# A change to a kernel

A Trainium2 kernel in raw Bass. Each change is traced through the code before it is run; then its result is given, and at the end why.

## The inputs

From the reference program:

~~~python
D_MODEL = 1024
BATCH = 1
SEQ = 256
DEPTH = 2
HEAD_DIM = 64
MIX_WIDTH = D_MODEL
N_HEADS_A = (MIX_WIDTH // 2) // (2 * HEAD_DIM)
DV_A = 2 * HEAD_DIM
N_HEADS_B = (MIX_WIDTH // 2) // HEAD_DIM
DILATED_PATTERNS = ((128, 1), (512, 4), (2048, 16))
N_HEADS_C = (MIX_WIDTH // 2) // HEAD_DIM
MOBA_BLOCK = 256
MOBA_TOPK = 3
MOBA_Q_CHUNK = 16
N_HEADS_D = (MIX_WIDTH // 2) // HEAD_DIM
FORGET_BIAS_INIT = 4.0
Q_BLOCK = 128
NUM_BUCKETS = 32
MAX_DISTANCE = 128
N_BIAS_HEADS = max(N_HEADS_A + N_HEADS_B, N_HEADS_C)
D_FF = -(-8 * D_MODEL // (3 * 256)) * 256
LN_EPS = 1e-5
DEEPNORM_ALPHA = (2 * DEPTH) ** 0.25
DEEPNORM_BETA = (8 * DEPTH) ** -0.25
ATTN_SCALE = HEAD_DIM ** -0.5
AB_SIZES = [N_HEADS_A * 2 * HEAD_DIM, N_HEADS_A * 2 * HEAD_DIM, N_HEADS_A * DV_A,
            N_HEADS_B * HEAD_DIM, N_HEADS_B * HEAD_DIM, N_HEADS_B * HEAD_DIM]
CD_SIZES = [N_HEADS_C * HEAD_DIM] * 3 + [N_HEADS_D * HEAD_DIM] * 3 + [N_HEADS_D]
IN_AB = sum(AB_SIZES)
NA_KH = 8
def setup_inputs(seed=0):
    out = dict(first_inputs(seed))
    for name, value in second_inputs(seed + 1).items():
        if name != "x":
            out[name + "_2"] = value
    return out
def setup_inputs(seed=0):
    import zlib
    import numpy as np
    out = dict(_drawn_inputs(seed))
    spreads = {}
    factors = {'b_ada': 3.955,
     'diff_subln_g': 8.0,
     'forget_b': 32.056,
     'b_ada_2': 2.797,
     'norm_g_2': 8.0,
     'qk_norm_g_2': 8.0,
     'na_rpb_2': 8.0,
     'wa_sink_2': 8.0}
    for name, (base, spread) in spreads.items():
        noise = np.random.default_rng([zlib.crc32(name.encode()), seed]).standard_normal(out[name].shape)
        drawn = base * np.exp(spread * noise) if base else spread * noise
        out[name] = jnp.asarray(drawn.astype(out[name].dtype))
    for name, factor in factors.items():
        out[name] = (out[name] * factor).astype(out[name].dtype)
    return out
~~~

## The kernel

This version passes the check below. Parts that the changes do not touch are left out, as marked.

~~~python
from contextlib import ExitStack
import numpy as np
import concourse.bass as bass
from concourse import mybir
F32 = mybir.dt.float32
F32R = mybir.dt.float32r
ALU = mybir.AluOpType
ACT = mybir.ActivationFunctionType
AX = mybir.AxisListType
P = 128
D = 1024
NT = D // P
T = 256
# ... lines 14 to 17 left out
CW = 256
KC = 8
PIECE = 2
SPLIT = 4
RAW = 4
# ... lines 23 to 32 left out
def shape_constants():
# ... lines 34 to 40 left out
    for kv in range(2):
        m = np.zeros((P, P), f)
        m[kv * HD + np.arange(P) % HD, np.arange(P)] = 1
        c[f"dup{kv}"] = m
# ... lines 45 to 77 left out
class Tally:
    def __init__(self, sem, credit=0):
        self.sem, self.total, self.credit = sem, credit, credit
    def take(self, n):
        at = self.total
        self.total += n
        return at
class At:
    def __init__(self, reg, u, unroll, n):
        self.reg, self.u, self.unroll, self.n = reg, u, unroll, n
    def __call__(self, f):
        first = f(self.u)
        if self.reg is None:
            return first
        steps = [f(self.u + self.unroll * k) for k in range(self.n)]
        by = steps[1] - steps[0]
        assert all(b - a == by for a, b in zip(steps, steps[1:])), steps
        return self.reg * by + first if by else first
def each(eng, lo, hi, unroll, body, chain=None, links=0):
    n = (hi - lo) // unroll
    if n < 2:
        for s in range(lo, hi):
            body(At(None, s, 1, 1))
        return
    with eng.Fori(0, n) as reg:
        if chain:
            chain.enter(reg, links)
        for u in range(unroll):
            body(At(reg, lo + u, unroll, n))
        if chain:
            chain.leave(n)
    for s in range(lo + n * unroll, hi):
        body(At(None, s, 1, 1))
class Chain:
    def __init__(self, eng, sem):
        self.eng, self.sem, self.k, self.reg, self.per = eng, sem, 0, None, 0
    def enter(self, reg, per):
        self.reg, self.per, self.start = reg, per, self.k
    def leave(self, n):
        assert self.k - self.start == self.per, (self.k - self.start, self.per)
        self.k, self.reg = self.start + n * self.per, None
    def link(self, ins):
        self.k += 1
        ins.then_inc(self.sem, 1)
        self.eng.wait_ge(self.sem, self.reg * self.per + self.k if self.reg is not None else self.k)
class Chunk:
    def __init__(self, n, kind, weight, k0, kt, c0, cw, order):
        self.n, self.kind, self.weight = n, kind, weight
        self.k0, self.kt, self.c0, self.cw, self.order = k0, kt, c0, cw, order
        self.pieces = []
class Piece:
    def __init__(self, g, chunk, k0, kt):
        self.g, self.chunk, self.k0, self.kt = g, chunk, k0, kt
class Stage:
    def __init__(self, kind, *, a_out=None, ada=None, bias=None, bias_in=None, chunks=None, diff=None,
                 first=None, gain=None, gain_b=None, gate=None, groups=None, h_wait=None, half=None, hidden=None,
                 hi=None, host=None, items=None, koff=None, ktile=None, last_ln=None, layer=None, hosted=None,
                 mm=None, n=None, name=None, nblk=None, normed=None, o_wait=None, out=None, pairs=None,
                 q_in=None, qoff=None, qtile=None, ready=None, rmm=None, ro=None, root=None, rows=None, sums=None, scale=None,
                 shift=None, silu=None, sink=None, sq=None, steps=None, take=None, unroll=None, vblk=None,
                 vcol=None, vrow=None, vw=None, what=None, x=None, x_out=None, a32=None):
        self.kind, self.a_out, self.ada, self.bias, self.bias_in = kind, a_out, ada, bias, bias_in
        self.chunks, self.diff, self.first, self.gain, self.gain_b = chunks, diff, first, gain, gain_b
        self.gate, self.groups, self.h_wait, self.half, self.hidden = gate, groups, h_wait, half, hidden
        self.hi, self.host, self.items, self.koff, self.ktile = hi, host, items, koff, ktile
        self.last_ln, self.layer, self.hosted, self.mm, self.n = last_ln, layer, hosted, mm, n
        self.name, self.nblk, self.normed, self.o_wait, self.out = name, nblk, normed, o_wait, out
        self.pairs, self.q_in, self.qoff, self.qtile, self.ready = pairs, q_in, qoff, qtile, ready
        self.rmm, self.ro, self.root, self.rows, self.sums, self.scale = rmm, ro, root, rows, sums, scale
        self.shift, self.silu, self.sink, self.sq, self.steps = shift, silu, sink, sq, steps
        self.take, self.unroll, self.vblk, self.vcol, self.vrow = take, unroll, vblk, vcol, vrow
        self.vw, self.what, self.x, self.x_out, self.a32 = vw, what, x, x_out, a32
class Group:
    def __init__(self, n, tally, done):
        self.n, self.tally, self.done = n, tally, done
class Item:
    def __init__(self, what, chunk, grp, host, n):
        self.what, self.chunk, self.grp, self.host, self.n = what, chunk, grp, host, n
class Rows:
# ... lines 157 to 164 stand in the diff
        _build(nc, ctx, a, c, out)
def _build(nc, ctx, a, c, out):
    def sem(name):
        return ctx.enter_context(nc.semaphore(name))
    def sb(name, shape, dt=F32):
        return ctx.enter_context(nc.sbuf_tensor(name, shape, dt))
    X = sb("X", [P, NT, 2 * T])
    HH = sb("H_hi", [P, NT, 2 * T], F32R)
    HL = sb("H_lo", [P, NT, 2 * T], F32R)
    RAWS = sb("raw_weights", [P, RAW, KC * CW])
    WH = sb("weight_hi", [P, SPLIT, PIECE * CW], F32R)
    WL = sb("weight_lo", [P, SPLIT, PIECE * CW], F32R)
# ... lines 177 to 192 left out
    ACC = sb("ada_partial", [P, 2, 2, CW])
# ... lines 194 to 204 left out
    def region(name, shape, dt=F32, at=None):
        size = 4 * int(np.prod(shape[1:]))
        if at is None:
# ... lines 208 to 254 left out
    landed = [sem(f"chunk_landed{i}") for i in range(RAW)]
# ... lines 256 to 290 left out
    W = {"ada": [a["w_ada"][0], a["w_ada"][1], a["w_ada_2"][0], a["w_ada_2"][1]]}
    counts = {"a": 0, "f": 0}
    def view(w):
        return w.rearrange("(t p) n -> p t n", p=P)
    def chunk(kind, w, k0, kt, c0, cw=CW, order=None):
        ch = Chunk(len(CHUNKS), kind, w, k0, kt, c0, cw, order)
        CHUNKS.append(ch)
        if kind == "g":
            for k in range(0, kt, PIECE):
                pc = Piece(len(PIECES), ch, k, min(PIECE, kt - k))
                PIECES.append(pc)
                ch.pieces.append(pc)
        else:
            ch.raw_order = counts[kind]
            counts[kind] += 1
        return ch
    def group(engine):
        tally = ev_act if engine == "act" else ev_dve
        g = Group(n=len(GROUPS), tally=tally, done=tally.take(1) + 1)
        GROUPS.append(g)
        return g
    ada_at = {"m": 0, "c": 0}
    ADA_CHUNKS = [24, 24, 36, 36]
    def ada_chunk():
        m, k = ada_at["m"], ada_at["c"]
        ch = chunk("a", view(W["ada"][m]), 0, KC, CW * k, order=(m, k))
        ADA.append(ch)
        ada_at["c"] += 1
        if ada_at["c"] == ADA_CHUNKS[m]:
            ada_at.update(m=m + 1, c=0)
        return ch
    PLAN = []
    state = {"q_in": 0, "normed": None}
    def add(kind, **k):
        now = dict(h_wait=h_ready.total, o_wait=o_done.total, a_out=len(ADA), x=x_ready.total,
                   bias_in=bias_in.total, last_ln=False)
        PLAN.append(Stage(kind, **{**now, **k}))
        return PLAN[-1]
    def ada_run(n):
        add("ada", chunks=[ada_chunk() for _ in range(n)])
    def mod(kind, ada, shift, scale, n, gain=None, gain_b=None, last_ln=False):
        s = add(kind, ada=ada, shift=shift, scale=scale, n=n, gain=gain, gain_b=gain_b, last_ln=last_ln)
# ... lines 333 to 336 left out
            if kind == "ln":
                s.mean, s.cen = mean_mm.take(1), centred.take(8)
        if kind == "ln":
            s.x_out = x_ready.take(1)
        if not last_ln:
            s.src = mod_src.take(8) if kind != "mod" else None
            s.hi, s.t2, s.h = (t.take(8) for t in (mod_hi, mod_t2, h_ready))
    def ffn(w_in, w_out, n, ada, gate, half, hosted, first):
# ... lines 345 to 378 stand in the diff
        state.update(q_in=st.done, normed=None)
    def attention(name, pairs, unroll, **k):
        s = add("attn", name=name, pairs=pairs, unroll=unroll, **state, **k)
        s.tper = 2 if s.diff else 4
        s.units, s.bias_in = 4 * pairs, bias_in.total
        s.q, s.v = q_staged.take(pairs), v_staged.take(pairs)
        s.sc, s.mx, s.ex = scores.take(s.units), nmax.take(s.units), exp_done.take(s.units)
        s.sk = sink_done.take(s.units) if s.sink else None
# ... lines 387 to 391 left out
                  bias=bias, out=lambda p: out_tile + p)
    def t5(h0):
        def bias(p, hh, qt):
            return "bias", T * (h0(p, hh)) + (P if qt == 0 else 0), P * (qt + 1)
        return bias
    add("setup")
    ada_run(8)
    mod("mod", 0, 0, 1, T)
# ... lines 400 to 436 stand in the diff
            root=qn_root.take(1), out=qn_out.take(13), rmm=rope_mm.take(7), ro=rope_out.take(7),
            q_in=state["q_in"], bias_in=bias_in.total)
        state["normed"] = (qn_out.total, rope_out.total)
        two = dict(diff=False, nblk=lambda qt: 4, qoff=0, koff=0, vblk=0, vrow=640)
        attention("neighbourhood", 4, 1, sink=None, qtile=lambda p: p, ktile=lambda p: p,
                  vcol=lambda p: P * p, vw=P,
                  bias=lambda p, hh, qt: ("bias", 512 * (2 * p + hh) + T * qt, T), out=lambda p: p, **two)
        attention("window", 4, 2, sink=(lambda p, hh: 8 * l + 2 * p + hh) if l == 0 else
                  (lambda p, hh: 8 + 2 * p + hh), qtile=lambda p: 4 + p, ktile=lambda p: 5 + p // 2,
                  vcol=lambda p: 512 + HD * (p // 2), vw=HD,
                  bias=lambda p, hh, qt: ("window", qt, T), out=lambda p: 4 + p, **two)
        if not last:
            one = dict(diff=False, nblk=lambda qt: 2, qoff=T, koff=T, vblk=2, vrow=640, bias=None)
            attention("context_a", 4, 1, sink=None, qtile=lambda p: p, ktile=lambda p: p,
                      vcol=lambda p: P * p, vw=P, out=lambda p: p, **one)
            attention("context_b", 4, 2, sink=lambda p, hh: 2 * p + hh, qtile=lambda p: 4 + p,
# ... lines 453 to 459 stand in the diff
    assert len(ADA) == sum(ADA_CHUNKS), len(ADA)
    for s, after in zip(PLAN, PLAN[1:] + [None]):
        s.hosted = after.a_out if after else len(ADA)
    def raw_ap(n, kt, cw):
        return RAWS[:, n % RAW, 0:kt * cw].rearrange("p (t n) -> p t n", t=kt)
    def wait_landed(eng, at, f):
        eng.wait_ge(landed[f(at.u).n % RAW], at(lambda s: 16 * (f(s).n // RAW + 1)))
    def wait_slot(eng, at, f):
        if f(at.u).n < RAW:
            return
        before = lambda s: CHUNKS[f(s).n - RAW]
        if before(at.u).kind == "g":
            eng.wait_ge(lo_done, at(lambda s: before(s).pieces[-1].g + 1))
# ... lines 473 to 478 stand in the diff
        eng.sem_inc(count, 1)
    block = ctx.enter_context(nc.Block())
    @block.sync
    def _(sp):
        def load(at, f):
            ch = f(at.u)
            wait_slot(sp, at, f)
            src = ch.weight[:, ch.k0:ch.k0 + ch.kt, bass.ds(at(lambda s: f(s).c0), ch.cw)]
            sp.dma_start(raw_ap(ch.n, ch.kt, ch.cw), src).then_inc(landed[ch.n % RAW], 16)
# ... lines 488 to 508 stand in the diff
                    load_one(ch)
            elif s.kind == "qkv":
                for it in s.items:
                    load_one(it.chunk)
                    if it.host:
                        load_one(it.host)
            elif s.kind == "ffn_in":
                ffn_in(s)
            elif s.kind == "proj":
                for g in s.groups:
                    for ch in g.chunks:
                        load_one(ch)
                    if g.host:
                        load_one(g.host)
        sp.wait_ge(out_cp, 4)
        sp.dma_start(out.rearrange("a (q p) d -> p (a q) d", p=P), OUTR[:, :, :]).then_inc(out_dma, 16)
        sp.wait_ge(out_dma, 16)
    @block.gpsimd
    def _(pool):
        chain = Chain(pool, pool_chain)
        def const(dst, src):
            pool.dma_start(dst, src).then_inc(const_in, 16)
        def setup():
            for t in credited:
                pool.sem_inc(t.sem, t.credit)
# ... lines 534 to 545 left out
            chain.link(pool.memset(RPB[:, :, :, :], 0.0))
# ... lines 547 to 580 left out
        def low(s):
# ... lines 582 to 589 left out
            each(pool, 0, 8, 2, tile)
        def ffn_in(s):
            def step(at):
                t = at(lambda k: 2 * k)
                pool.wait_ge(act_hi.sem, at(lambda k: s.hi + k + 1))
                pool.tensor_tensor(AL[:, bass.ds(t, 2), 0:s.n], T2[:, :, 0:s.n],
                                   AH[:, bass.ds(t, 2), 0:s.n].bitcast(F32), ALU.subtract
                                   ).then_inc(act_ready.sem, 1)
            each(pool, 0, 11, 1, step)
        def attn(s):
            vb = VB[:, 0:4 * s.vrow if s.vrow == 640 else 2 * s.vrow].rearrange("p (b n) -> p b n", n=s.vrow)
            nb = s.nblk(1)
            def pair(at):
                wait_apart(pool, scores.sem, at(lambda p: s.sc + 4 * p), pool_waited)
# ... lines 604 to 608 left out
                wait_apart(pool, pv_done.sem, at(lambda p: s.pv + p), pool_waited)
# ... lines 610 to 615 left out
            each(pool, 0, s.pairs, s.unroll, pair)
# ... lines 617 to 632 left out
    def _(pe):
        closed, one = {"at": 0}, At(None, 0, 1, 1)
# ... lines 635 to 640 left out
        def ada(at, f):
            if f(at.u).raw_order > closed["at"]:
                sum_rows(at, lambda s: ADA[f(s).raw_order - 1])
# ... lines 644 to 663 left out
        def features(at, f, grp, kt_all, k_base, xh, xl, n, width=2, left=None, ready=None):
            ch = f(at.u)
            for i, pc in enumerate(ch.pieces):
                pe.wait_ge(lo_done, at(lambda s: f(s).pieces[i].g + 1))
                wh = WH[:, pc.g % SPLIT, :].rearrange("p (t n) -> p t n", n=CW)
                wl = WL[:, pc.g % SPLIT, :].rearrange("p (t n) -> p t n", n=CW)
# ... lines 670 to 680 left out
        def tokens(ch, grp, n, col, cw, bank_of, at_col):
            def part(wh, wl, k, kk):
                for tt in range(n // P):
# ... lines 684 to 688 left out
                    ins = mm(o, lo, wh[:, k, col:col + cw], False, kk == KC - 1)
                return ins
            return part
        def modulated(last):
            return lambda kk: pe.wait_ge(h_ready.sem, last - NT + kk + 1)
        def qkv(s):
            for it in s.items:
                ch, grp = it.chunk, it.grp
                ready = modulated(s.ready) if it is s.items[0] else None
                if it.what[0] == "forget":
                    close(s.hosted)
                    wait_landed(pe, one, lambda _: ch)
                    pe.wait_ge(ada_out, s.hosted)
                    w = raw_ap(ch.n, KC, 8)
                    for k in range(KC):
                        mm(B_ADA[0:8, 0:T], w[:, k, :], HH[:, k, 0:T].bitcast(F32), k == 0, False)
                        ins = mm(B_ADA[0:8, 0:T], w[:, k, :], HL[:, k, 0:T].bitcast(F32), False, k == KC - 1)
                    ins.then_inc(forget_used, 1)
                    continue
                wait_bank(one, lambda _: grp)
                pair = PAIR[grp.n % 2]
                if it.what[0] == "v":
                    part = tokens(ch, grp, s.n, 0, CW, lambda tt: pair[tt // 2], lambda tt: CW * (tt % 2))
                    features(one, lambda _: ch, grp, KC, 0, HH, HL, s.n, 0, part)
                elif it.what[0] == "kv":
                    part = tokens(ch, grp, s.n, P, P, lambda tt: pair[1], lambda tt: P * tt)
                    features(one, lambda _: ch, grp, KC, 0, HH, HL, s.n, 1, part)
                else:
                    features(one, lambda _: ch, grp, KC, 0, HH, HL, it.n, ready=ready)
                if it.host:
                    ada(one, lambda _: it.host)
            close(s.hosted)
        def ffn_in(s):
            def step(at, ready=None):
# ... lines 723 to 735 stand in the diff
            if not s.hidden:
                pe.wait_ge(o_done.sem, s.ready)
            def hidden(kk):
                if kk % 2 == 0:
                    pe.wait_ge(act_ready.sem, s.ready - NF // 2 + kk // 2 + 1)
            def two(at):
                for b in range(2):
                    grp = lambda k: s.groups[2 * k + b]
                    wait_bank(at, lambda k: grp(k).grp)
                    for j in range(len(grp(0).chunks)):
                        features(at, lambda k: grp(k).chunks[j], grp(at.u).grp, kt, KC * j, xh, xl, s.n,
                                 ready=hidden if s.hidden and at.u == 0 and b == 0 else None)
                    if grp(at.u).host:
                        ada(at, lambda k: grp(k).host)
            for k in range(2):
                two(At(None, k, 1, 1))
            close(s.hosted)
# ... lines 753 to 804 left out
        def qk_norm(s):
            for i, (t, w) in enumerate(s.items):
# ... lines 807 to 811 left out
            for i, (t, w) in enumerate(s.items):
# ... lines 813 to 822 left out
            for kv in range(2):
                mm(BANK[kv][:, :], dup[kv][:, :], KB[:, 4, :], True, True).then_inc(rope_mm.sem, 1)
        def attn(s):
# ... lines 826 to 853 left out
            each(pe, 0, s.pairs, s.unroll, pair)
# ... lines 855 to 861 left out
        for s in PLAN:
            if s.kind == "setup":
                setup()
            elif s.kind == "ada":
                for ch in s.chunks:
                    ada(one, lambda _, ch=ch: ch)
                close(s.hosted)
            elif s.kind in ("ln", "rms"):
                stats(s)
            elif s.kind == "qkv":
                qkv(s)
# ... lines 873 to 886 left out
    def ahead(at, f, split, late):
# ... lines 888 to 890 left out
        if PIECES[p.g + SPLIT].chunk.n - p.chunk.n > RAW:
            late.append(p.g + SPLIT)
# ... lines 893 to 895 left out
    def _(act):
        chain = Chain(act, act_chain)
        late = list(range(SPLIT))
        one = At(None, 0, 1, 1)
        def split(at, f):
            p = f(at.u)
            ch = p.chunk
            wait_landed(act, at, lambda s: f(s).chunk)
            act.wait_ge(piece_used.sem, at(lambda s: f(s).g + 1))
            act.activation(WH[:, p.g % SPLIT, 0:p.kt * CW].rearrange("p (t n) -> p t n", n=CW),
                           raw_ap(ch.n, ch.kt, CW)[:, p.k0:p.k0 + p.kt, :], ACT.Copy).then_inc(hi_done, 1)
# ... lines 907 to 953 left out
        def modulate(s):
            act.wait_ge(ada_out, s.a_out)
            ad = AD[s.ada]
            def tile(at):
# ... lines 958 to 960 left out
                wait_apart(act, h_ready.sem, at(lambda k: s.h + k - 1), act_waited)
# ... lines 962 to 969 left out
            each(act, 0, 8, 2, tile)
        def qkv(s):
            for it in s.items:
                if it.what[0] == "forget":
                    continue
                for p in it.chunk.pieces:
                    ahead(one, lambda _: p, split, late)
                used(one, lambda _: it.chunk.pieces[-1])
                pair, kind, n = PAIR[it.grp.n % 2], it.what[0], it.n
                if kind in "qk":
                    dst, t = (QB if kind == "q" else KB), it.what[1]
                    for j in range(2):
                        ins = act.activation(dst[:, t + j, 0:n], pair[j][:, 0:n], ACT.Copy,
                                             scale=SCALE if s.first and kind == "q" else 1.0)
                elif kind == "v":
                    row = D if s.first else 640
                    v = VB[:, 0:n // P * row].rearrange("p (b n) -> p b n", n=row)
                    for j in range(n // T):
                        ins = act.activation(v[:, 2 * j:2 * j + 2, it.what[1]:it.what[1] + CW],
                                             pair[j][:, :].rearrange("p (b n) -> p b n", b=2), ACT.Copy)
                else:
                    v = VB[:, :].rearrange("p (b n) -> p b n", n=640)
                    act.activation(KB[:, 4, :], pair[0][:, :], ACT.Copy)
                    ins = act.activation(v[:, :, 512:640], pair[1][:, :].rearrange("p (b n) -> p b n", b=4),
                                         ACT.Copy)
                ins.then_inc(ev_act.sem, 1)
        def ffn_in(s):
            n = s.n
            def hidden_hi(at):
                t = at(lambda k: 2 * k)
                wait_apart(act, act32.sem, at(lambda k: s.a32 + k + 1), act_waited)
                act.activation(AH[:, bass.ds(t, 2), 0:n], T2[:, :, 0:n], ACT.Copy).then_inc(act_hi.sem, 1)
            def step(at):
                gg = s.steps[at.u].gg
                for i in range(KC // PIECE):
                    ahead(at, lambda k: s.steps[k].g.pieces[i], split, late)
                used(at, lambda k: s.steps[k].g.pieces[-1])
                act.wait_ge(act32.sem, at(lambda k: s.a32 + k))
                act.activation(T1[:, 0, 0:n], PAIR[gg.n % 2][0][:, 0:n], ACT.Silu)
                act.activation(T1[:, 1, 0:n], PAIR[gg.n % 2][1][:, 0:n], ACT.Silu).then_inc(silu_g.sem, 1)
                act.wait_ge(silu_g.sem, at(lambda k: s.silu + k + 1))
                act.sem_inc(ev_act.sem, 1)
# ... lines 1012 to 1018 stand in the diff
                for ch in g.chunks:
                    for p in ch.pieces:
                        ahead(one, lambda _: p, split, late)
        def sub_norm(s):
            act.wait_ge(o_done.sem, s.o_wait)
            for t in range(4):
                if t >= 2:
                    act.wait_ge(sub_mm, t - 1)
# ... lines 1027 to 1032 left out
        def forget_bias(s):
# ... lines 1034 to 1037 left out
            chain.link(act.activation(FD_ABS, FD_ABS, ACT.Exp, scale=-1.0))
            act.activation(FD_ABS, FD_ABS, ACT.Ln, bias=1.0).then_inc(fg_exp, 1)
        def qk_norm(s):
            act.wait_ge(ev_act.sem, s.q_in)
            for i, (t, w) in enumerate(s.items):
# ... lines 1043 to 1049 left out
        def attn(s):
            def pair(at):
                for hh in range(2):
                    for qt in range(2):
# ... lines 1054 to 1056 left out
                        wait_apart(act, turned.sem, at(lambda p: s.tu + s.tper * (p - 1) + back + 1), act_waited)
# ... lines 1058 to 1068 left out
            each(act, 0, s.pairs, s.unroll, pair)
        for s in PLAN:
            if s.kind == "setup":
                setup()
            elif s.kind == "ada":
# ... lines 1074 to 1079 left out
            elif s.kind == "qkv":
                qkv(s)
# ... lines 1082 to 1098 left out
    def _(dve):
        chain = Chain(dve, dve_chain)
        late = list(range(SPLIT))
        closed = {"at": 0, "read": 0}
        one = At(None, 0, 1, 1)
        def split(at, f):
            p = f(at.u)
            ch = p.chunk
            dve.wait_ge(hi_done, at(lambda s: f(s).g + 1))
            dve.tensor_tensor(WL[:, p.g % SPLIT, 0:p.kt * CW].rearrange("p (t n) -> p t n", n=CW),
                              raw_ap(ch.n, ch.kt, CW)[:, p.k0:p.k0 + p.kt, :],
                              WH[:, p.g % SPLIT, 0:p.kt * CW].rearrange("p (t n) -> p t n", n=CW).bitcast(F32),
# ... lines 1111 to 1117 left out
        def ada(at, f):
            ch = f(at.u)
            nv = 1 if ch.order[0] < 2 else 2
            if ch.raw_order > closed["at"] + 1:
                columns(at, lambda s: ADA[f(s).raw_order - 2])
            wait_landed(dve, at, f)
            w = raw_ap(ch.n, KC, CW)
            if ch.raw_order >= 2:
                dve.wait_ge(ada_sum, at(lambda s: f(s).raw_order - 1))
            for k in range(KC):
                for v in range(nv):
                    acc = ACC[:, ch.raw_order % 2, v, :]
                    i = k if ch.order[0] < 2 else 8 + 2 * k + v
                    if k == 0:
                        ins = dve.tensor_scalar(acc, w[:, k, :], SILU_C[:, i:i + 1], None, ALU.mult)
                    else:
                        ins = dve.scalar_tensor_tensor(out=acc, in0=w[:, k, :], scalar=SILU_C[:, i:i + 1], in1=acc,
                                                       op0=ALU.mult, op1=ALU.add)
                if k < KC - 1:
                    chain.link(ins)
            ins.then_inc(ada_used, 1)
        def ahead_of(at, f, host=None):
            for i in range(len(f(at.u).pieces)):
                if host and i == len(f(at.u).pieces) - 2:
                    ada(at, host)
                ahead(at, lambda k: f(k).pieces[i], split, late)
# ... lines 1144 to 1147 left out
        def columns(at, f):
# ... lines 1149 to 1161 left out
            closed["read"] = max(closed["read"], f(at.u + at.unroll * (at.n - 1)).raw_order + 1)
        def setup():
# ... lines 1164 to 1172 left out
            chain.link(dve.tensor_copy(E_COLS[:, :], b0[:, 376:385]))
# ... lines 1174 to 1180 left out
            chain.link(ins)
# ... lines 1182 to 1189 left out
            chain.link(dve.tensor_tensor(LPROD[:, :, :], pairs[:, :, 0, :], pairs[:, :, 1, :], ALU.mult))
# ... lines 1191 to 1194 left out
            chain.link(ins)
            dve.sem_inc(region_free, 1)
# ... lines 1197 to 1200 left out
        def norm(s):
            n, ad = s.n, AD[s.ada]
            rms = s.kind == "rms"
            if rms:
                g = G_COLS[:, s.gain:s.gain + 8][:, :, None].broadcast_to([P, 8, 2])
                chain.link(dve.tensor_tensor(GS[:, :, :], ad[:, 8 * s.scale:8 * s.scale + 8, :], g, ALU.mult))
# ... lines 1207 to 1212 left out
            if s.kind != "mod":
                dve.wait_ge(rstd_sq.sem, s.rstd + 1)
                chain.link(dve.reciprocal(RB[:, 0:n], RB[:, 0:n]))
            linked = s.kind == "ln"
            def tile(at):
                par, t = at.u % 2, at(lambda k: k)
                x = flat(X[:, bass.ds(t, 1), 0:n])
                if s.kind != "mod":
# ... lines 1221 to 1225 left out
                    else:
                        chain.link(ins)
# ... lines 1228 to 1236 left out
                    src = T1[:, par, cols] if rms else flat(X[:, bass.ds(t, 1), cols])
                    sc = GS[:, bass.ds(t, 1), v] if rms else ad[:, bass.ds(at(lambda k: 8 * s.scale + k), 1), v]
                    sh = ad[:, bass.ds(at(lambda k: 8 * s.shift + k), 1), v]
                    ins = dve.tensor_scalar(flat(HH[:, bass.ds(t, 1), cols]), src, sc, sh, ALU.mult, ALU.add)
                ins.then_inc(mod_hi.sem, 1)
            each(dve, 0, 8, 2, tile, chain if linked else None, 2)
            if s.kind == "ln":
                dve.drain().then_inc(x_ready.sem, 1)
# ... lines 1245 to 1252 stand in the diff
                pair = PAIR[s.steps[at.u].ug.n % 2]
                for j in range(2):
                    ins = dve.tensor_tensor(T2[:, j, 0:n], T1[:, j, 0:n], pair[j][:, 0:n], ALU.mult)
                ins.then_inc(act32.sem, 1)
                dve.wait_ge(act32.sem, at(lambda k: s.a32 + k + 1))
# ... lines 1258 to 1264 stand in the diff
            close(s.hosted)
        def proj(s):
            n, ad = s.n, AD[s.ada]
            for m, g in enumerate(s.groups):
                for ch in g.chunks:
                    ahead_of(one, lambda _: ch, (lambda _: g.host) if g.host and ch is g.chunks[-1] else None)
                used(one, lambda _: g.chunks[-1].pieces[-1])
                pair = PAIR[g.grp.n % 2]
                if m == 0 and s.half:
                    chain.link(dve.tensor_scalar(GS[:, :, :], ad[:, 8 * s.gate:8 * s.gate + 8, :], 0.5, None, ALU.mult))
                if s.first:
# ... lines 1276 to 1278 left out
                    chain.link(ins)
# ... lines 1280 to 1289 left out
                chain.link(ins)
                dve.sem_inc(g.grp.tally.sem, 1)
            dve.sem_inc(x_ready.sem, 1)
            close(s.hosted)
        def sub_norm():
            for t in range(4):
                dve.wait_ge(sub_rt, t + 1)
                o, r = OF[:, t, :], T2[:, t % 2, 0:T]
                chain.link(dve.reciprocal(r, r))
                chain.link(dve.scalar_tensor_tensor(out=o, in0=o, scalar=E_COLS[:, 0:1], in1=r, op0=ALU.mult,
                                                    op1=ALU.mult))
                chain.link(dve.tensor_copy(HH[:, t, 0:T], o))
                dve.tensor_tensor(HL[:, t, 0:T], o, HH[:, t, 0:T].bitcast(F32), ALU.subtract).then_inc(sub_out, 1)
        def forget_bias(s):
# ... lines 1304 to 1309 left out
            chain.link(dve.drain())
            chain.link(dve.tensor_tensor(FD_MIN, FD_MIN, FD_ABS, ALU.subtract))
# ... lines 1312 to 1314 left out
            chain.link(dve.tensor_copy(CUMT[:, :, :], B_T[0][:, 0:16].rearrange("p (q h) -> p q h", q=2)))
# ... lines 1316 to 1325 left out
        def qk_norm(s):
            dve.wait_ge(bias_in.sem, s.bias_in)
            blocks = BT[:, :].rearrange("p (b k) -> p b k", k=T)
            chain.link(dve.tensor_tensor(blocks, blocks, NEIGH[:, None, :].broadcast_to([P, 16, T]), ALU.add))
            dve.wait_ge(qn_root.sem, s.root + 1)
            dve.reciprocal(RB[0:26, :], RB[0:26, :]).then_inc(qn_rstd, 1)
            for i, (t, w) in enumerate(s.items):
# ... lines 1333 to 1338 left out
            for r in range(5):
# ... lines 1340 to 1342 left out
                chain.link(dve.tensor_tensor(x, x, COS[:, :], ALU.mult))
                dve.tensor_tensor(x, x, T1[:, r % 2, 0:T], ALU.add).then_inc(rope_out.sem, 1)
            for kv in range(2):
                dve.wait_ge(rope_mm.sem, s.rmm + 6 + kv)
                dve.tensor_copy(KB[:, 5 + kv, :], BANK[kv][:, :]).then_inc(rope_out.sem, 1)
        def attn(s):
            dve.wait_ge(bias_in.sem, s.bias_in)
            links = 0
            def pair(at):
                k0 = chain.k
                for hh in range(2):
                    for qt in range(2):
                        j, nk = 2 * hh + qt, P * s.nblk(qt)
                        dve.wait_ge(scores.sem, at(lambda p: s.sc + 4 * p + j + 1))
                        if s.bias:
# ... lines 1358 to 1360 left out
                            chain.link(dve.tensor_tensor(BANK[j][:, 0:w], BANK[j][:, 0:w], b, ALU.add))
                        ins = dve.tensor_reduce(NM[:, j:j + 1], BANK[j][:, 0:nk], AX.X, ALU.max, negate=True)
                        if s.sink:
                            chain.link(ins)
# ... lines 1365 to 1368 left out
                for hh in range(2):
                    for qt in range(2):
# ... lines 1371 to 1373 left out
                        for jj in ((qt, j) if s.diff else (j,)):
                            dve.wait_ge(exp_done.sem, at(lambda p: s.ex + 4 * p + jj + 1))
                            if s.sink:
                                dve.wait_ge(sink_done.sem, at(lambda p: s.sk + 4 * p + jj + 1))
                                chain.link(dve.tensor_tensor(RS[:, jj:jj + 1], RS[:, jj:jj + 1], ES[:, jj:jj + 1],
                                                             ALU.add))
                            chain.link(dve.reciprocal(RI[:, jj:jj + 1], RS[:, jj:jj + 1]))
                        p1 = PR[:, j, 0:nk]
                        if s.diff:
                            p0 = PR[:, qt, 0:nk]
                            chain.link(dve.tensor_scalar(p1, p1, RI[:, j:j + 1], LAM[:, 4:5], ALU.mult, ALU.mult))
# ... lines 1385 to 1390 left out
                if s.diff:
                    dve.tensor_copy(OF[:, at.u, :] if at.reg is None else
                                    flat(OF[:, bass.ds(at(lambda p: p), 1), :]), B_STAT[:, 0:T]
                                    ).then_inc(o_done.sem, 1)
                else:
# ... lines 1396 to 1398 left out
                    chain.link(dve.tensor_copy(hi, B_STAT[:, 0:T]))
                    dve.tensor_tensor(lo, B_STAT[:, 0:T], hi.bitcast(F32), ALU.subtract).then_inc(o_done.sem, 1)
            per = (4 if s.bias else 0) + (4 if s.sink else 0) + 4 + (4 if s.sink else 0) + (2 if s.diff else 1)
            each(dve, 0, s.pairs, s.unroll, pair, chain, per * s.unroll)
        for s in PLAN:
            if s.kind == "setup":
                setup()
            elif s.kind == "ada":
                for ch in s.chunks:
                    ada(one, lambda _, ch=ch: ch)
                close(s.hosted)
# ... lines 1410 to 1413 left out
            elif s.kind == "qkv":
                for it in s.items:
                    ahead_of(one, lambda _: it.chunk, (lambda _: it.host) if it.host else None)
                    if it is s.items[-2] and s.items[-1].grp is None:
                        close(s.hosted)
                close(s.hosted)
# ... lines 1420 to 1435 left out
_INS = ["x", "c", "rel_bias", "w_ada", "b_ada", "ln_g", "ln_b", "w_in_ab", "diff_lambda", "diff_subln_g",
        "w_in_cd", "forget_b", "w_o", "w_ffn_in", "w_ffn_out", "c_2", "ctx_2", "c_ctx_2", "w_ada_2", "b_ada_2",
        "norm_g_2", "w_ffn_up_2", "w_ffn_down_2", "w_in_2", "w_out_2", "qk_norm_g_2", "na_rpb_2", "wa_sink_2"]
def kernel(**inputs):
# ... lines 1440 to 1447 left out
    for name, v in shape_constants().items():
# ... lines 1449 to 1455 left out
~~~

## The check

Each version is built for the chip and then run in the instruction-level simulator with its race detector on. The run must end, and the outputs must be finite and agree with the reference within bounds. A version can fail by a data race, a semaphore race, a deadlock, NaN or inf, wrong values, a read of memory that it has not written, or a refusal by the build. The simulator fills memory that was never written with NaN and refuses most reads of bytes that still belong to an earlier tile.

## Change 1, to the kernel above

~~~diff
--- before.py
+++ after.py
@@ -157,8 +157,8 @@
     def __init__(self, chunks, host, grp):
         self.chunks, self.host, self.grp = chunks, host, grp
 class Step:
-    def __init__(self, g, u, hosts, gg, ug):
-        self.g, self.u, self.hosts, self.gg, self.ug = g, u, hosts, gg, ug
+    def __init__(self, g, u, host, gg, ug):
+        self.g, self.u, self.host, self.gg, self.ug = g, u, host, gg, ug
 def build(nc, a, c, out):
     ctx = ExitStack()
     with ctx:
@@ -345,34 +345,32 @@
         steps, host, before = [], hosted, len(ADA)
         for s in range(NF // 2):
             g = chunk("g", view(w_in), 0, KC, CW * s)
-            h1 = ada_chunk() if host else None
+            a1 = ada_chunk() if host else None
             u = chunk("g", view(w_in), 0, KC, DFF + CW * s)
-            h2 = ada_chunk() if host else None
-            steps.append(Step(g=g, u=u, hosts=[h1, h2] if host else [None, None],
-                               gg=group("act"), ug=group("dve")))
+            steps.append(Step(g=g, u=u, host=a1, gg=group("act"), ug=group("dve")))
         add("ffn_in", n=n, steps=steps, silu=silu_g.take(11), a32=act32.take(11), hi=act_hi.take(11),
             ready=act_ready.take(11), host=host, a_out=before)
         groups, before = [], len(ADA)
         for m in range(4):
             cs = [chunk("g", view(w_out), k, min(KC, NF - k), CW * m) for k in range(0, NF, KC)]
-            groups.append(Rows(chunks=cs, host=ada_chunk() if host and ada_at["m"] < 4 else None,
+            groups.append(Rows(chunks=cs, host=ada_chunk() if host and m < 3 else None,
                                grp=group("dve")))
         add("proj", n=n, groups=groups, ada=ada, gate=gate, half=half, hidden=True, first=first,
             ready=act_ready.total, x_out=x_ready.take(1), a_out=before)
     def w_out(w, n, ada, gate, first, hosted):
         before = len(ADA)
-        groups = [Rows(chunks=[chunk("g", view(w), 0, KC, CW * m)], host=ada_chunk() if hosted else None,
+        groups = [Rows(chunks=[chunk("g", view(w), 0, KC, CW * m)], host=ada_chunk() if m < hosted else None,
                        grp=group("dve")) for m in range(4)]
         add("proj", n=n, groups=groups, ada=ada, gate=gate, half=False, hidden=False, first=first,
             ready=o_done.total, x_out=x_ready.take(1), a_out=before)
-    def qkv(w, items, n, every, q_n):
+    def qkv(w, items, n, hosted, q_n):
         st = add("qkv", n=n, items=[], ready=h_ready.total, first=n == T)
         for c0, what in items:
             if what[0] == "forget":
                 st.items.append(Item(what=what, chunk=chunk("f", view(w), 0, KC, c0, 8), grp=None, host=None, n=n))
             else:
                 ch = chunk("g", view(w), 0, KC, c0)
-                host = ada_chunk() if every and len(st.items) % every == every - 1 else None
+                host = ada_chunk() if len(st.items) < hosted else None
                 st.items.append(Item(what=what, chunk=ch, grp=group("act"), host=host,
                                      n=q_n if what[0] == "q" else n))
         st.done = ev_act.total
@@ -400,37 +398,37 @@
     qkv(a["w_in_ab"][0],
         [(0, ("q", 0)), (256, ("q", 2)), (512, ("k", 0)), (768, ("k", 2)), (1024, ("v", 0)), (1280, ("v", 256)),
          (1536, ("q", 4)), (1792, ("q", 6)), (2048, ("k", 4)), (2304, ("k", 6)), (2560, ("v", 512)),
-         (2816, ("v", 768))], T, 1, T)
+         (2816, ("v", 768))], T, 9, T)
     add("bias", what="t5", rows=(0, 12), take=bias_in.take(32))
     causal_heads("differential", 0, 0, 0, 0, t5(lambda p, hh: p), diff=True)
     add("sub_norm")
     causal_heads("dilated", 4, 4, 512, 4, t5(lambda p, hh: 4 + 2 * p + hh))
-    w_out(a["w_o"][0], T, 0, 2, True, True)
+    w_out(a["w_o"][0], T, 0, 2, True, 3)
     mod("ln", 0, 3, 4, T, gain=0, gain_b=32)
     ffn(a["w_ffn_in"][0], a["w_ffn_out"][0], T, 0, 5, False, True, True)
     mod("ln", 1, 0, 1, T, gain=8, gain_b=40)
     qkv(a["w_in_cd"][0],
         [(0, ("q", 0)), (256, ("q", 2)), (512, ("k", 0)), (768, ("k", 2)), (1024, ("v", 0)), (1280, ("v", 256)),
          (1536, ("q", 4)), (1792, ("q", 6)), (2048, ("k", 4)), (2304, ("k", 6)), (2560, ("v", 512)),
-         (2816, ("v", 768)), (3072, ("forget",))], T, 2, T)
+         (2816, ("v", 768)), (3072, ("forget",))], T, 7, T)
     add("bias", what="t5", rows=(12, 8), take=bias_in.take(32))
     causal_heads("moba", 0, 0, 0, 0, t5(lambda p, hh: 2 * p + hh))
     add("forget_bias")
     causal_heads("forget", 4, 4, 512, 4,
                  lambda p, hh, qt: ("bias", 512 * (2 * p + hh) + T * qt, P * (qt + 1)))
-    w_out(a["w_o"][1], T, 1, 2, True, False)
+    w_out(a["w_o"][1], T, 1, 2, True, 3)
     mod("ln", 1, 3, 4, T, gain=16, gain_b=48)
-    ffn(a["w_ffn_in"][1], a["w_ffn_out"][1], T, 1, 5, False, False, True)
+    ffn(a["w_ffn_in"][1], a["w_ffn_out"][1], T, 1, 5, False, True, True)
     mod("ln", 1, 0, 0, T, gain=24, gain_b=56, last_ln=True)
     for l in range(DEPTH):
         last = l == DEPTH - 1
         n = 2 * T
         mod("rms", 2 + l, 0, 1, n, gain=64 + 24 * l)
-        ffn(a["w_ffn_up_2"][l, 0], a["w_ffn_down_2"][l, 0], n, 2 + l, 2, True, not last, False)
+        ffn(a["w_ffn_up_2"][l, 0], a["w_ffn_down_2"][l, 0], n, 2 + l, 2, True, True, False)
         mod("rms", 2 + l, 3, 4, n, gain=64 + 24 * l + 8)
         qkv(a["w_in_2"][l],
             [(0, ("q", 0)), (256, ("q", 2)), (512, ("q", 4)), (768, ("q", 6)), (1024, ("k", 0)),
-             (1280, ("k", 2)), (1536, ("v", 0)), (1792, ("v", 256)), (2048, ("kv",))], n, 0 if last else 1, T if last else n)
+             (1280, ("k", 2)), (1536, ("v", 0)), (1792, ("v", 256)), (2048, ("kv",))], n, 8, T if last else n)
         add("bias", what="na", layer=l, take=bias_in.take(16 * 37))
         tiles = [(i, 2 * T) for i in (12, 8, 9, 10, 11)] + [(i, T if last else n) for i in (4, 5, 6, 7, 0, 1, 2, 3)]
         add("qk_norm", layer=l, items=tiles, sq=qn_sq.take(13), sums=qn_sums.take(13), mm=qn_mm.take(13),
@@ -453,7 +451,7 @@
                       ktile=lambda p: 5 + p // 2, vcol=lambda p: 512 + HD * (p // 2), vw=HD,
                       out=lambda p: 4 + p, **one)
         n2 = T if last else 2 * T
-        w_out(a["w_out_2"][l], n2, 2 + l, 5, False, not last)
+        w_out(a["w_out_2"][l], n2, 2 + l, 5, False, 1 if last else 3)
         mod("rms", 2 + l, 6, 7, n2, gain=64 + 24 * l + 16)
         ffn(a["w_ffn_up_2"][l, 1], a["w_ffn_down_2"][l, 1], n2, 2 + l, 8, True, not last, False)
     add("finish")
@@ -473,6 +471,8 @@
         else:
             eng.wait_ge(ada_used if before(at.u).kind == "a" else forget_used,
                         at(lambda s: before(s).raw_order + 1))
+    def unroll(s):
+        return 4 if s.host else 2
     act_waited, pool_waited = sem("act_waited"), sem("pool_waited")
     def wait_apart(eng, on, value, count):
         eng.wait_ge(on, value)
@@ -488,21 +488,15 @@
         def load_one(ch):
             load(At(None, 0, 1, 1), lambda s: ch)
         def ffn_in(s):
-            parts = 2 if not s.host else 4
             def step(at):
                 load(at, lambda k: s.steps[k].g)
                 if s.host:
-                    load(at, lambda k: s.steps[k].hosts[0])
+                    load(at, lambda k: s.steps[k].host)
                 load(at, lambda k: s.steps[k].u)
-                if s.host:
-                    load(at, lambda k: s.steps[k].hosts[1])
             step(At(None, 0, 1, 1))
-            if not s.host:
-                step(At(None, 1, 1, 1))
-                each(sp, 2, 10, 2, step)
-                step(At(None, 10, 1, 1))
-            else:
-                each(sp, 1, 11, RAW // parts, step)
+            step(At(None, 1, 1, 1))
+            each(sp, 2, 10, unroll(s), step)
+            step(At(None, 10, 1, 1))
         for s in PLAN:
             if s.kind == "ada":
                 for ch in s.chunks:
@@ -723,13 +717,11 @@
                 wait_bank(at, lambda k: s.steps[k].gg)
                 features(at, lambda k: s.steps[k].g, s.steps[at.u].gg, KC, 0, HH, HL, s.n, ready=ready)
                 if s.host:
-                    ada(at, lambda k: s.steps[k].hosts[0])
+                    ada(at, lambda k: s.steps[k].host)
                 wait_bank(at, lambda k: s.steps[k].ug)
                 features(at, lambda k: s.steps[k].u, s.steps[at.u].ug, KC, 0, HH, HL, s.n)
-                if s.host:
-                    ada(at, lambda k: s.steps[k].hosts[1])
             step(At(None, 0, 1, 1), modulated(s.h_wait))
-            each(pe, 1, 11, 1, step)
+            each(pe, 1, 11, unroll(s), step)
             close(s.hosted)
         def proj(s):
             xh, xl, kt = (AH, AL, NF) if s.hidden else (HH, HL, NT)
@@ -1012,7 +1004,7 @@
                 for i in range(KC // PIECE):
                     ahead(at, lambda k: s.steps[k].u.pieces[i], split, late)
                 hidden_hi(at)
-            each(act, 0, 10, 1 if s.host else 2, step)
+            each(act, 0, 10, unroll(s), step)
             step(At(None, 10, 1, 1))
         def proj(s):
             for g in s.groups:
@@ -1245,8 +1237,8 @@
         def ffn_in(s):
             n = s.n
             def step(at):
-                ahead_of(at, lambda k: s.steps[k].g, (lambda k: s.steps[k].hosts[0]) if s.host else None)
-                ahead_of(at, lambda k: s.steps[k].u, (lambda k: s.steps[k].hosts[1]) if s.host else None)
+                ahead_of(at, lambda k: s.steps[k].g, (lambda k: s.steps[k].host) if s.host else None)
+                ahead_of(at, lambda k: s.steps[k].u)
                 used(at, lambda k: s.steps[k].u.pieces[-1])
                 dve.wait_ge(silu_g.sem, at(lambda k: s.silu + k + 1))
                 dve.wait_ge(act_ready.sem, at(lambda k: s.ready + k))
@@ -1258,7 +1250,7 @@
                 dve.sem_inc(ev_dve.sem, 1)
             if s.host:
                 step(At(None, 0, 1, 1))
-                each(dve, 1, 10, 1, step, chain, 2 * (KC - 1))
+                each(dve, 1, 10, unroll(s), step, chain, unroll(s) * (KC - 1))
             else:
                 each(dve, 0, 10, 2, step)
             step(At(None, 10, 1, 1))
~~~

### Trace

**Step 1. The diff, in order.**
- `Step`: `hosts` (two) becomes `host` (one).
- `ffn`: each step allocates g, one ada chunk, u. The projection hosts for `m < 3`.
- `w_out`: hosts for `m < hosted`. `qkv`: hosts the first `hosted` items.
- Call sites: `qkv` gets 9, 7, 8, 8; `w_out` gets 3, 3, 3, 1; the second-layer `ffn` and the last layer's first `ffn` become hosted.
- New `unroll(s)`: 4 if hosted, else 2.
- sync `ffn_in`: steps 0 and 1 peeled, `each(sp, 2, 10, unroll(s))`, then step 10. It touches `RAWS` slots and `landed`.
- tensor `ffn_in`: `each(pe, 1, 11, unroll(s))`, one `ada` per step.
- scalar: `each(act, 0, 10, unroll(s))`.
- vector: one host, `each(dve, 1, 10, unroll(s), ..., unroll(s) * (KC - 1))`.

**Step 2. Does the number of ada chunks match the assert?**
- `ada_run(8)` gives 8.
- First layer: qkv 9 gives 17, w_out 3 gives 20, ffn 11+3 gives 34.
- Second layer: 7 gives 41, 3 gives 44, 14 gives 58.
- l=0: 14 gives 72, 8 gives 80, 3 gives 83, 14 gives 97.
- l=1: 14 gives 111, 8 gives 119, 1 gives 120.

`sum(ADA_CHUNKS)` is 24+24+36+36 = 120, so the assert holds with no hidden allocation.

**Step 3. Is each vector allocated before its stage?** A vector of 1024 takes 4 chunks.
- Layer 0: gate 2 needs 12 and has 17; shift 3 and scale 4 need 20 and have 20; gate 5 needs 24 and has 31.
- Matrix 1 (from 24): scale 1 needs 32, has 34; gate 2 needs 36, has 41; scale 4 needs 44, has 44; gate 5 needs 48, has 55.
- Matrix 2 (from 48): 56 against 58, 60 against 69, 68 against 72, 72 against 80, 80 against 83, 84 against 94.
- Matrix 3 (from 84): 92 against 97, 96 against 108, 104 against 111, 108 against 119, 116 against 120, 120 against 120.

Every need is met by `a_out`.

**Step 4. Do the raw and split slots repeat per loop trip?** A hosted step has 3 chunks, so unroll 4 moves 12 chunks, and 12 % `RAW` = 0. It moves 32 pieces, and 32 % `SPLIT` = 0. An unhosted pair moves 4 chunks and 16 pieces. For `wait_slot`, n-4 is the u chunk of step k-2 for g, the g chunk of step k-1 for the host, and the ada chunk of step k-1 for u. With steps 0 and 1 peeled, these kinds are the same on each trip. `gg` and `ug` advance one each per step, so `PAIR[... % 2]` also repeats. The slot arithmetic closes.

**Step 5. Does the vector chain count agree?** `ada` links for `k < KC - 1`, 7 per host. Four hosts give 28 = `4 * (KC - 1)`. The range 1..10 has n = 9 // 4 = 2, covering steps 1..8, then step 9, then step 10. The interior of `columns` is left out; the old constant 2*7 for two hosts left no chain link for it, so 28 is consistent.

**Step 6. Is the weight matrix constant across trips of one static instruction?** `load` uses `ch = f(at.u)` and `ch.weight[...]`, with only the column going through `at(lambda s: f(s).c0)`. The matrix is therefore fixed by the first trip's chunk. Matrices change at ADA indices 24, 48 and 84.

The first `ffn` begins at index 20, so step k hosts chunk 20+k and the change falls at step 4. The sync loop has lo 2, hi 10, unroll 4, n = 2:
- u=2: first trip step 2, chunk 22, matrix 0, c0 = 256*22 = 5632. Second trip step 6, chunk 26, matrix 1, c0 = 512.
- u=3: step 3, chunk 23, matrix 0, c0 = 5888; then step 7, chunk 27, matrix 1, c0 = 768.
- u=4 and u=5: chunks 24/28 and 25/29, all matrix 1.

**Step 7. Does the assert in `At.__call__` stop this?** `steps` has two entries, 5632 and 512, so `by` = -5120. `zip(steps, steps[1:])` yields one pair and is true by construction. Both columns lie within the 6144 of the matrix. The second trip copies `w_ada[0]` columns 512..767 and 768..1023 where `w_ada[1]` columns are due. The semaphore counts stay right, so nothing stalls.

**Step 8. Was the old kernel free of this?** Old counts were 8, 20, 24 before the first ffn; its steps hosted 24..45, all matrix 1. The later hosted loops used 56..77 (matrix 2) and 95..116 (matrix 3). No loop crossed a matrix. The new placement creates the crossing.

**Step 9. The other crossings.** The second-layer ffn starts at 44, and step 4 hosts 48. The sync loop's second trips for steps 6 and 7 (chunks 50, 51, of `w_ada_2[0]`) are read from `w_ada[1]`.

On vector, `nv = 1 if ch.order[0] < 2 else 2` is evaluated at trace time. Step 1 hosts 45 with nv 1, and step 5 hosts 49, which needs nv 2. Its second conditioning row is not accumulated, and `i = k` selects the wrong `SILU_C` column. The l=0 second ffn starts at 83; the sync loop from step 2 holds 85..92, all matrix 3, so its loads are sound.

**Step 10. Where do the results land?** `columns(at, lambda s: ADA[f(s).raw_order - 2])` in the vector loop covers chunk 20 at step 2 and chunk 24 at step 6, again across matrices. Its body is left out. If it picks `AD[m]` from the first trip's chunk, part of `AD[1]` would go unwritten, or keep an earlier content; printed lines do not settle which.

**Step 11. Are the wrong bytes consumed?** `mod("ln", 1, 0, 1, ...)` uses `AD[1]` columns `8 * s.shift + k`. Chunks 26 and 27 are matrix 1 columns 512..1023, the second half of shift 0, added into `HH` for the second layer's projections. Chunks 50 and 51 feed the matching shift in the second model's first norm. The values are finite and belong to another matrix.

**Step 12. Remaining places.** Projection and `w_out` use `At(None, ...)`, so a crossing there is harmless. qkv is static as well. Loads still carry `wait_slot`, so no new race shows.

**Step 13. Weighing.** The wrong matrix reads happen on every schedule and no printed assert catches them. Finite wrong modulation is the forecast. A read of unwritten `AD` columns, through the unseen `columns`, is the main alternative.

Verdict before the run: it gives wrong values (chance of passing: 6 in 100).

### Result

The version deadlocked.

~~~text
DeadlockException: Deadlock detected!
simulate(): machine quiescent with 15 timeline(s) still parked — deadlock:
  Core 0: PE waits for DVE, DVE waits for ACT, ACT waits for PE.
  The program has branches, so an instruction said to be still to come may never run.
  Core 0: PE is stuck at I-3602 (Matmult, kernel.py:630): ada_out (Sem109) is 23 and must be >= 24. DVE I-22181 (TensorTensor, kernel.py:1153) adds 1 on each pass of its loop, and DVE is stuck in that loop at I-22146; 79 more instructions would add to it.
  Core 0: DVE is stuck at I-22146 (TensorTensor, kernel.py:1100): hi_done (Sem104) is 112 and must be >= 113. ACT I-16267 (Activation, kernel.py:897) adds 1 on each pass of its loop, and ACT is stuck in that loop at I-16358; 731 more instructions would add to it.
  Core 0: ACT is stuck at I-16358 (Activation, kernel.py:897): piece_used (Sem106) is 112 and must be >= 113. PE I-3550 (Matmult, kernel.py:630) adds 1 on each pass of its loop, and PE is stuck in that loop at I-3602; 727 more instructions would add to it.
  Core 0: PL is stuck at I-29485 (FusedRegOps, just before kernel.py:589): act_hi (Sem137) is 
~~~

## Trying a fix

PE needs `ada_out` 24 and sees 23. DVE waits for `hi_done` 113, ACT for `piece_used` 113: piece 112 likely reuses the slot of piece 108, the first u piece of step 5, behind PE's `ada` call for host chunk 25. In `ada`, `ch.raw_order > closed["at"] + 1` is judged at trace time. With 20 closed, looped step 1 hosts 21: no `columns`. Step 5, chunk 25, reuses that body, so chunk 23 is never read out. The change moved the stage's second host chunk out of peeled step 0. A repair must peel step 1 on vector. The same first-trip slip picks matrix and `nv` where hosts cross 24, 48 or 84: stages starting at 20, 44 and 83. Those must be straight-line; `unroll` serves all four engines and keeps the allocation.

~~~diff
--- before.py
+++ after.py
@@ -473,5 +473,8 @@
                         at(lambda s: before(s).raw_order + 1))
     def unroll(s):
-        return 4 if s.host else 2
+        if not s.host:
+            return 2
+        same = s.steps[0].host.order[0] == s.steps[-1].host.order[0]
+        return 4 if same else len(s.steps)
     act_waited, pool_waited = sem("act_waited"), sem("pool_waited")
     def wait_apart(eng, on, value, count):
@@ -1251,5 +1254,6 @@
             if s.host:
                 step(At(None, 0, 1, 1))
-                each(dve, 1, 10, unroll(s), step, chain, unroll(s) * (KC - 1))
+                step(At(None, 1, 1, 1))
+                each(dve, 2, 10, unroll(s), step, chain, unroll(s) * (KC - 1))
             else:
                 each(dve, 0, 10, 2, step)
~~~

Vector's loop now covers steps 2 to 9, and each of its four hosts lies beyond `closed["at"] + 1`, so every trip reads its columns and the chain still has 28 links. Crossing stages get unroll 11, so `each` takes its static path and every chunk names its own matrix. The risks are the longer program and the left-out bodies of `columns`, `sum_rows` and `close`. Static hosted stages already use these bodies, which makes a pass likely. Chance of passing: 80 in 100.

The patched version passed the check.

The pass confirms that the two edits together suffice; neither was tested alone, and the patched version was not run on a chip. It cures the fault but gives up rolled loops in three of five hosted stages. "Those must be straight-line" is too strong: host counts that keep stages off a crossing would also do. "A repair must peel step 1 on vector" is too strong as well: making every hosted stage straight-line would also emit the missing call. `nv` changes only at 48, so it goes wrong only in the stage at 44. For the stage at 83 the printed loads and `nv` are right; only the left-out bodies of `columns` and `sum_rows` could go wrong, a guess. `load` could still assert one `ch.weight` per loop body.

## Why change 1 failed

A trace-time `if` on `f(at.u)` is decided once for each slot of a rolled body, and later trips inherit that choice. Every hosted ffn that begins right after a close has the condition false for its first two chunks. The body of `close` is left out, so the 20 in `closed["at"]` is inferred; an `ada_out` stuck at 23, with chunk 23 the first one not read out, fits it. The earlier kernel hosted both in peeled step 0, which protected its loop from step 1.

Peeling step 1 as well makes every slot emit `columns` in the stages that stay rolled. A chip would hang too (not run), since the Trainium skill's page "Debugging Trainium Hangs" names unsatisfiable waits as a cause.

The trace in hindsight. Step 5's count of 28 chain links holds, but it counted only those links and did not ask whether all four slots of the vector body emit the same instructions. Evaluating `if ch.raw_order > closed["at"] + 1:` at `at.u` = 1, 2, 3, 4 gives false, true, true, true, while step 5 of the stage needs true.

Step 10 quoted the `columns` call for steps 2 and 6 of the stage and passed over steps 1 and 5. Step 7's "nothing stalls" is false: it checked the loads only. Step 13 built its forecast of a finished run on it.

The second fault named, `ch.weight` frozen across a matrix change, follows from the printed code but did not decide the run: it stopped in the first ffn, with the vector engine still in step 5, before it multiplied chunk 26, the first chunk whose load names the wrong matrix. The patched version does not have it. Its hosted stages that start at 20, 44 and 83 are straight-line, and those that stay rolled, at 58 and 97, host one matrix each.

To carry over. When a rolled loop's unroll, start or work per step changes, evaluate every trace-time `if`, and every plain value such as `nv` or `ch.weight`, that depends on `at.u` for each slot and compare it with what the later trips need. Recount the semaphore increments behind any branch on which the first trip and a later one differ.
